# A change to a kernel

A Trainium2 kernel in Tile. Each change is traced through the code before it is run; then its result is given, and at the end why.

## The reference

~~~python
import math
import jax, jax.numpy as jnp
from jax import lax
import numpy as np
D_MODEL = 2048
BATCH = 1
SEQ = 256
DEPTH = 2
N_A_LAYERS = DEPTH // 2
N_B_LAYERS = DEPTH - N_A_LAYERS
RMS_EPS = 1e-6
E_A = D_MODEL
POOL_WINDOWS = (2, 4, 8, 16)
N_POOL_GROUPS = len(POOL_WINDOWS)
POOL_GROUP_DIM = E_A // N_POOL_GROUPS
HEAD_DIM = 128
HEADS_PER_GROUP = D_MODEL // HEAD_DIM
DILATED_PAIRS = ((128, 1), (512, 4), (2048, 16))
N_DIL_GROUPS = len(DILATED_PAIRS)
E_B = HEADS_PER_GROUP * HEAD_DIM
ROPE_THETA = 10000.0
NEG_INF = -1e30
kernel_name = "yoco_pool_dilated_hybrid"
def rmsnorm(x, g):
    xf = x.astype(jnp.float32)
    inv = lax.rsqrt(jnp.mean(xf * xf, axis=-1, keepdims=True) + RMS_EPS)
    return (xf * inv).astype(x.dtype) * g
def rope_tables(seq):
    inv_freq = 1.0 / (ROPE_THETA ** (jnp.arange(0, HEAD_DIM, 2, dtype=jnp.float32) / HEAD_DIM))
    ang = jnp.arange(seq, dtype=jnp.float32)[:, None] * inv_freq[None, :]
    return jnp.cos(ang), jnp.sin(ang)
def apply_rope(t, cos, sin):
    tf = t.astype(jnp.float32)
    t1, t2 = tf[..., : HEAD_DIM // 2], tf[..., HEAD_DIM // 2:]
    c, s = cos[None, :, None, :], sin[None, :, None, :]
    return jnp.concatenate([t1 * c - t2 * s, t2 * c + t1 * s], axis=-1).astype(t.dtype)
def multiscale_causal_pool(u):
    b, s, _ = u.shape
    u4 = u.reshape(b, s, N_POOL_GROUPS, POOL_GROUP_DIM)
    csum = jnp.cumsum(u4.astype(jnp.float32), axis=1)
    csum = jnp.concatenate([jnp.zeros_like(csum[:, :1]), csum], axis=1)
    win = jnp.asarray(POOL_WINDOWS, dtype=jnp.int32)
    t1 = jnp.arange(1, s + 1, dtype=jnp.int32)[:, None]
    lower = jnp.maximum(t1 - win[None, :], 0)
    c_lo = csum[:, lower, jnp.arange(N_POOL_GROUPS)[None, :], :]
    count = jnp.minimum(t1, win[None, :]).astype(jnp.float32)
    mean = (csum[:, 1:] - c_lo) / count[None, :, :, None]
    return (mean - u4.astype(jnp.float32)).astype(u.dtype)
def dilated_window_attention(q, k, v, window, dilation):
    b, s, h, hd = q.shape
    d = dilation
    nb = window // dilation
    m = s // d
    nblk = -(-m // nb)
    m_pad = nblk * nb
    def residues(t):
        return t.reshape(b, m, d, h, hd).transpose(0, 2, 3, 1, 4)
    qr, kr, vr = residues(q), residues(k), residues(v)
    qb = jnp.pad(qr, ((0, 0), (0, 0), (0, 0), (0, m_pad - m), (0, 0))).reshape(b, d, h, nblk, nb, hd)
    kv_pad = ((0, 0), (0, 0), (0, 0), (nb, m_pad - m), (0, 0))
    kp = jnp.pad(kr, kv_pad).reshape(b, d, h, nblk + 1, nb, hd)
    vp = jnp.pad(vr, kv_pad).reshape(b, d, h, nblk + 1, nb, hd)
    kb = jnp.concatenate([kp[:, :, :, :-1], kp[:, :, :, 1:]], axis=4)
    vb = jnp.concatenate([vp[:, :, :, :-1], vp[:, :, :, 1:]], axis=4)
    scores = jnp.einsum('bdhnqc,bdhnkc->bdhnqk', qb, kb).astype(jnp.float32) * (1.0 / math.sqrt(hd))
    r_idx = jnp.arange(nb)[:, None]
    c_idx = jnp.arange(2 * nb)[None, :]
    band = (c_idx >= r_idx) & (c_idx <= r_idx + nb)
    blk = jnp.arange(nblk)[:, None, None]
    mask = band[None] & (blk * nb + c_idx[None] >= nb)
    scores = jnp.where(mask[None, None, None], scores, NEG_INF)
    lse = jax.nn.logsumexp(scores, axis=-1)
    p = jnp.exp(scores - lse[..., None]).astype(v.dtype)
    out = jnp.einsum('bdhnqk,bdhnkc->bdhnqc', p, vb)
    out = out.reshape(b, d, h, m_pad, hd)[:, :, :, :m]
    lse = lse.reshape(b, d, h, m_pad)[:, :, :, :m]
    out = out.transpose(0, 3, 1, 2, 4).reshape(b, s, h, hd)
    lse = lse.transpose(0, 3, 1, 2).reshape(b, s, h)
    return out, lse
def setup_inputs(seed: int = 0) -> dict:
    key = jax.random.key(seed)
    ks = jax.random.split(key, 13)
    f32 = jnp.float32
    x = jax.random.normal(ks[0], (BATCH, SEQ, D_MODEL), f32)
    norm_a = 1.0 + 0.1 * jax.random.normal(ks[1], (N_A_LAYERS, D_MODEL), f32)
    w_in_a = jax.random.normal(ks[2], (N_A_LAYERS, D_MODEL, 2 * E_A), f32) * D_MODEL ** -0.5
    w_grp_a = jax.random.normal(ks[3], (N_A_LAYERS, N_POOL_GROUPS, POOL_GROUP_DIM, POOL_GROUP_DIM), f32) * POOL_GROUP_DIM ** -0.5
    scale_a = 1.0 + 0.1 * jax.random.normal(ks[4], (N_A_LAYERS, E_A), f32)
    w_out_a = jax.random.normal(ks[5], (N_A_LAYERS, E_A, D_MODEL), f32) * E_A ** -0.5
    norm_kv = 1.0 + 0.1 * jax.random.normal(ks[6], (D_MODEL,), f32)
    w_k = jax.random.normal(ks[7], (D_MODEL, E_B), f32) * D_MODEL ** -0.5
    w_v = jax.random.normal(ks[8], (D_MODEL, E_B), f32) * D_MODEL ** -0.5
    norm_b = 1.0 + 0.1 * jax.random.normal(ks[9], (N_B_LAYERS, D_MODEL), f32)
    w_in_b = jax.random.normal(ks[10], (N_B_LAYERS, D_MODEL, N_DIL_GROUPS * E_B + E_B), f32) * D_MODEL ** -0.5
    w_out_b = jax.random.normal(ks[11], (N_B_LAYERS, E_B, D_MODEL), f32) * E_B ** -0.5
    norm_f = 1.0 + 0.1 * jax.random.normal(ks[12], (D_MODEL,), f32)
    return {"x": x, "norm_a": norm_a, "w_in_a": w_in_a, "w_grp_a": w_grp_a, "scale_a": scale_a,
            "w_out_a": w_out_a, "norm_kv": norm_kv, "w_k": w_k, "w_v": w_v, "norm_b": norm_b,
            "w_in_b": w_in_b, "w_out_b": w_out_b, "norm_f": norm_f}
def reference(x, norm_a, w_in_a, w_grp_a, scale_a, w_out_a, norm_kv, w_k, w_v, norm_b, w_in_b, w_out_b, norm_f):
    b, s, _ = x.shape
    cos, sin = rope_tables(s)
    k_shared = None
    v_shared = None
    for layer in range(DEPTH):
        if layer < N_A_LAYERS:
            i = layer
            hdn = rmsnorm(x, norm_a[i])
            proj = hdn @ w_in_a[i]
            u, gate = proj[..., :E_A], proj[..., E_A:]
            pooled = multiscale_causal_pool(u)
            y = jnp.einsum('bsgc,gcd->bsgd', pooled, w_grp_a[i]).reshape(b, s, E_A) * scale_a[i]
            x = x + (y * jax.nn.silu(gate)) @ w_out_a[i]
            if layer == N_A_LAYERS - 1:
                kv_in = rmsnorm(x, norm_kv)
                k_shared = apply_rope((kv_in @ w_k).reshape(b, s, HEADS_PER_GROUP, HEAD_DIM), cos, sin)
                v_shared = (kv_in @ w_v).reshape(b, s, HEADS_PER_GROUP, HEAD_DIM)
        else:
            i = layer - N_A_LAYERS
            hdn = rmsnorm(x, norm_b[i])
            proj = hdn @ w_in_b[i]
            q_all = proj[..., : N_DIL_GROUPS * E_B].reshape(b, s, N_DIL_GROUPS, HEADS_PER_GROUP, HEAD_DIM)
            gate = proj[..., N_DIL_GROUPS * E_B:]
            outs = []
            lses = []
            for g, (window, dilation) in enumerate(DILATED_PAIRS):
                q = apply_rope(q_all[:, :, g], cos, sin)
                o_g, lse_g = dilated_window_attention(q, k_shared, v_shared, window, dilation)
                outs.append(o_g)
                lses.append(lse_g)
            alpha = jax.nn.softmax(jnp.stack(lses, axis=0), axis=0)
            merged = jnp.sum(alpha[..., None].astype(x.dtype) * jnp.stack(outs, axis=0), axis=0)
            merged = merged.reshape(b, s, E_B)
            x = x + (merged * jax.nn.silu(gate)) @ w_out_b[i]
    return rmsnorm(x, norm_f)
_drawn_inputs = setup_inputs
def setup_inputs(seed=0):
    import zlib
    import numpy as np
    out = dict(_drawn_inputs(seed))
    spreads = {}
    factors = {'norm_kv': 3.938, 'norm_b': 3.834}
    for name, (base, spread) in spreads.items():
        noise = np.random.default_rng([zlib.crc32(name.encode()), seed]).standard_normal(out[name].shape)
        drawn = base * np.exp(spread * noise) if base else spread * noise
        out[name] = __import__('jax').numpy.asarray(drawn.astype(out[name].dtype))
    for name, factor in factors.items():
        out[name] = (out[name] * factor).astype(out[name].dtype)
    return out
~~~

## The kernel

This version passes the check below.

~~~python
import math
from contextlib import ExitStack
import numpy as np
import concourse.bass as bass
import concourse.tile as tile
from concourse import mybir
from concourse._compat import with_exitstack
F32 = mybir.dt.float32
F32R = mybir.dt.float32r
AF = mybir.ActivationFunctionType
ALU = mybir.AluOpType
P = 128
D = 2048
S = 256
KT = D // P
NH = 16
HD = 128
WINDOWS = (2, 4, 8, 16)
DILATED = ((128, 1), (512, 4), (2048, 16))
THETA = 10000.0
EPS = 1e-6
CW = 1024
SPLIT_AHEAD = 3
SPLIT_BUFS = 4
RAW_BUFS = 4
SLOTS = 54
def _units(w, cols):
    k = w.shape[0] // P
    t = w[:, cols].reshape(k, P, -1, P).transpose(2, 1, 0, 3)
    n = t.shape[0]
    return t.reshape(n, P, k * P // CW, CW).transpose(0, 2, 1, 3).reshape(-1, P, CW)
def _wide(w, cols):
    k = w.shape[0] // P
    t = w[:, cols].reshape(k // 2, 2, P, 512).transpose(0, 2, 1, 3)
    return t.reshape(-1, P, CW)
def _pack_weights(w_in_a, w_grp_a, w_out_a, w_k, w_v, w_in_b, w_out_b):
    parts = []
    for g in range(4):
        u = slice(512 * g, 512 * g + 512)
        parts.append(_wide(w_in_a, u) if g == 0 else _units(w_in_a, u))
        parts.append(_units(w_in_a, slice(D + 512 * g, D + 512 * g + 512)))
        parts.append(_wide(w_grp_a[g], slice(0, 512)))
    parts.append(_units(w_out_a, slice(0, D)))
    parts.append(_units(w_k, slice(0, D)))
    for j in range(4):
        parts.append(_wide(w_v, slice(512 * j, 512 * j + 512)))
    parts.append(_units(w_in_b, slice(3 * D, 4 * D)))
    for h in range(NH):
        for g in range(3):
            at = g * D + h * HD
            parts.append(_units(w_in_b, slice(at, at + HD)))
    first = _units(w_out_b, slice(0, 3 * P))
    parts.append(first[0::2])
    parts.append(first[1::2])
    parts.append(_units(w_out_b, slice(3 * P, D)))
    return np.ascontiguousarray(np.concatenate(parts, 0))
def _consts():
    half = HD // 2
    inv_freq = (1.0 / (THETA ** (np.arange(0, HD, 2, dtype=np.float32) / np.float32(HD)))).astype(np.float32)
    ang = inv_freq[:, None] * np.arange(S, dtype=np.float32)[None, :]
    cos, sin = np.cos(ang).astype(np.float32), np.sin(ang).astype(np.float32)
    c = np.concatenate([cos, cos], 0)
    s = np.concatenate([-sin, sin], 0)
    q = np.arange(S)[:, None]
    k = np.arange(S)[None, :]
    masks = []
    for window, dil in DILATED:
        ok = (k <= q) & ((q - k) % dil == 0) & (q - k <= window)
        masks.append(np.where(ok, 0.0, -1e30).astype(np.float32))
    m0 = np.concatenate([m[:P, :P] for m in masks], 1)
    m1 = np.concatenate([m[P:, :] for m in masks], 1)
    late = np.ascontiguousarray(np.concatenate([c, s, m0, m1], 1))
    rc = np.concatenate([1.0 / np.minimum(np.arange(1, 17), w) for w in WINDOWS]).astype(np.float32)
    early = np.ascontiguousarray(
        np.concatenate([np.eye(P, dtype=np.float32), np.broadcast_to(rc, (P, 64))], 1)
    )
    return early, late
@with_exitstack
def build(ctx: ExitStack, tc, w, xT, vecs, early, late, outT):
    nc = tc.nc
    V, A, G, T, SY = nc.vector, nc.scalar, nc.gpsimd, nc.tensor, nc.sync
    n_chunks = w.shape[0]
    const = ctx.enter_context(tc.tile_pool(name="const", bufs=1))
    acts = ctx.enter_context(tc.tile_pool(name="acts", bufs=1))
    wp = ctx.enter_context(tc.tile_pool(name="wp", bufs=1))
    work = ctx.enter_context(tc.tile_pool(name="work", bufs=2))
    ps = ctx.enter_context(tc.tile_pool(name="ps", bufs=1, space=bass.MemoryType.PSUM))
    raw, hi, lo = {}, {}, {}
    state = {"dma": 0, "split": 0}
    def load_to(c):
        while state["dma"] < min(c, n_chunks):
            i = state["dma"]
            raw[i] = wp.tile([P, CW], F32, tag="raw", name=f"raw{i}", bufs=RAW_BUFS)
            SY.dma_start(raw[i], w[i])
            state["dma"] += 1
    def split_to(c):
        while state["split"] < min(c, n_chunks):
            i = state["split"]
            load_to(i + 1)
            hi[i] = wp.tile([P, CW], F32R, tag="hi", name=f"hi{i}", bufs=SPLIT_BUFS)
            lo[i] = wp.tile([P, CW], F32R, tag="lo", name=f"lo{i}", bufs=SPLIT_BUFS)
            A.activation(hi[i], raw[i], AF.Copy)
            V.tensor_tensor(lo[i], raw[i], hi[i].bitcast(F32), ALU.subtract)
            del raw[i]
            state["split"] += 1
            load_to(i + 1 + RAW_BUFS)
    def need(c):
        split_to(c + 1 + SPLIT_AHEAD)
    vec = const.tile([P, 5 * KT], F32, name="vec")
    SY.dma_start(vec, vecs)
    g_a, s_a, g_kv, g_b, g_f = (vec[:, i * KT:(i + 1) * KT] for i in range(5))
    x = []
    for k in range(KT):
        xk = acts.tile([P, S], F32, tag="x", name=f"x{k}", bufs=KT)
        x.append(xk)
    def load_x(k):
        SY.dma_start(x[k], xT[k * P:(k + 1) * P, :])
    early_t = const.tile([P, 192], F32, name="early_t")
    late_t = const.tile([P, 512 + 3 * P + 3 * S], F32, name="late_t")
    ident = early_t[:, :P]
    cosT, sinT = late_t[:, :S], late_t[:, S:2 * S]
    mask0 = late_t[:, 512:512 + 3 * P]
    mask1 = late_t[:, 512 + 3 * P:]
    ones = const.tile([P, P], F32, name="ones")
    G.memset(ones, 1.0)
    for k in range(4):
        load_x(k)
        load_to(k // 2 + 1)
    def slot(dtype, name):
        return acts.tile([P, S], dtype, tag="s", name=name, bufs=SLOTS)
    def unit_bank(name):
        return ps.tile([P, 512], F32, tag="unit", name=name, bufs=3)
    def mm3(out, wh, wl, xs, first, last):
        xh, xl = xs
        T.matmul(out, wh, xh, start=first, stop=False)
        T.matmul(out, wh, xl, start=False, stop=False)
        T.matmul(out, wl, xh, start=False, stop=last)
    def chunk_mm(bank, c, xs, k0, ks, last_k=KT - 1):
        for k in ks:
            at = (k - k0) * P
            mm3(bank[:, :S], hi[c][:, at:at + P], lo[c][:, at:at + P], xs[k], k == 0, k == last_k)
    pos = {"c": 0}
    def unit(name, xs):
        bank = unit_bank(name)
        for j in range(2):
            c = pos["c"]
            need(c)
            chunk_mm(bank, c, xs, 8 * j, range(8 * j, 8 * j + 8))
            pos["c"] += 1
        return bank
    def split_x(tag, k, src, scale=None):
        if tag == "xs":
            t = acts.tile([P, 2 * S], F32R, tag=tag, name=f"{tag}{k}_{state['split']}", bufs=KT + 2)
            h, l = t[:, :S], t[:, S:]
        else:
            h, l = slot(F32R, f"{tag}h{k}"), slot(F32R, f"{tag}l{k}")
        if scale is None:
            A.activation(h, src, AF.Copy)
            V.tensor_tensor(l, src, h.bitcast(F32), ALU.subtract)
        else:
            A.activation(h, src, AF.Copy, scale=scale)
            V.scalar_tensor_tensor(l, src, scale, h.bitcast(F32), ALU.mult, ALU.subtract)
        return h, l
    def add_square(acc, src, first):
        sq = work.tile([P, S], F32, tag="sq", name="sq")
        if first:
            A.activation(acc, src, AF.Square)
        else:
            A.activation(sq, src, AF.Square)
            G.tensor_tensor(acc, acc, sq, ALU.add)
    def rms_columns(acc, name):
        b = ps.tile([P, 512], F32, tag="tp", name=f"col_{name}", bufs=1)
        for t in range(2):
            T.matmul(b[:, t:t + 1], acc[:, t * P:(t + 1) * P], ones[:, :1], start=True, stop=True)
        ms = const.tile([P, 2], F32, name=f"ms_{name}")
        V.tensor_scalar(ms, b[:, :2], 1.0 / D, EPS, ALU.mult, ALU.add)
        y = const.tile([P, 2], F32, name=f"y_{name}")
        tmp = const.tile([P, 2], F32, name=f"tmp_{name}")
        A.activation(tmp, ms, AF.Sqrt)
        V.reciprocal(y, tmp)
        V.tensor_tensor(tmp, y, y, ALU.mult)
        V.tensor_tensor(tmp, tmp, ms, ALU.mult)
        V.tensor_scalar(tmp, tmp, -0.5, 1.5, ALU.mult, ALU.add)
        V.tensor_tensor(y, y, tmp, ALU.mult)
        dg = work.tile([P, 2, P], F32, tag="dg", name=f"dg_{name}", bufs=1)
        for t in range(2):
            V.tensor_scalar(dg[:, t, :], ident, y[:, t:t + 1], None, ALU.mult)
        return y, dg
    def rms_broadcast(dg, name):
        b = ps.tile([P, 512], F32, tag="tp", name=f"bc_{name}", bufs=1)
        for t in range(2):
            T.matmul(b[:, t * P:(t + 1) * P], ones, dg[:, t, :], start=True, stop=True)
        return b[:, :S]
    acc_a = const.tile([P, S], F32, name="acc_a")
    xs = []
    first_banks = [ps.tile([P, 512], F32, tag=t, name=f"ub{i}", bufs=b)
                   for i, (t, b) in enumerate((("unit", 3), ("unit", 3), ("unit", 3), ("av", 1)))]
    for k in range(KT):
        xs.append(split_x("xs", k, x[k], g_a[:, k:k + 1]))
        add_square(acc_a, x[k], k == 0)
        if k % 2 == 0:
            need_c = k // 2
            split_to(need_c + 1)
        c = k // 2
        for n in range(4):
            at = (k % 2) * 512 + n * P
            mm3(first_banks[n][:, :S], hi[c][:, at:at + P], lo[c][:, at:at + P], xs[k], k == 0, k == KT - 1)
        if k + 4 < KT:
            load_x(k + 4)
            load_to((k + 4) // 2 + 1)
        if k == 8:
            SY.dma_start(early_t, early)
    pos["c"] = 8
    need(8)
    y_a, dg_a = rms_columns(acc_a, "a")
    inv_a = const.tile([P, S], F32, name="inv_a")
    ps_inv_a = rms_broadcast(dg_a, "a")
    V.tensor_copy(inv_a, ps_inv_a)
    pads = []
    for j in range(3):
        t = const.tile([P, 16 + S], F32, name=f"pad{j}")
        G.memset(t[:, :16], 0.0)
        pads.append(t)
    def pool_unit(bank, g, n):
        win = WINDOWS[g]
        V.tensor_tensor(pads[0][:, 16:], bank[:, :S], inv_a, ALU.mult)
        cur, step, at = pads[0], 1, 1
        while step < win:
            nxt = pads[at]
            V.tensor_tensor(nxt[:, 16:], cur[:, 16:], cur[:, 16 - step:16 + S - step], ALU.add)
            cur, at, step = nxt, 3 - at, step * 2
        u = pads[0][:, 16:]
        d = work.tile([P, S], F32, tag="pd", name="pd")
        V.scalar_tensor_tensor(d, cur[:, 16:], 1.0 / win, u, ALU.mult, ALU.subtract)
        V.tensor_tensor(d[:, :win], cur[:, 16:16 + win], early_t[:, P + 16 * g:P + 16 * g + win], ALU.mult)
        V.tensor_tensor(d[:, :win], d[:, :win], u[:, :win], ALU.subtract)
        return split_x("pl", f"{g}_{n}", d)
    zs = []
    for g in range(4):
        pooled, gates = [], []
        for n in range(4):
            bank = first_banks[n] if g == 0 else unit(f"u{g}_{n}", xs)
            pooled.append(pool_unit(bank, g, n))
        for n in range(4):
            bank = unit(f"ga{g}_{n}", xs)
            sg = slot(F32, f"sga{g}_{n}")
            V.tensor_tensor(sg, bank[:, :S], inv_a, ALU.mult)
            A.activation(sg, sg, AF.Silu)
            gates.append(sg)
        c = pos["c"]
        need(c)
        need(c + 1)
        for n in range(4):
            bank = unit_bank(f"y{g}_{n}")
            for k in range(4):
                at = (k % 2) * 512 + n * P
                cc = c + k // 2
                mm3(bank[:, :S], hi[cc][:, at:at + P], lo[cc][:, at:at + P], pooled[k], k == 0, k == 3)
            kz = 4 * g + n
            z = work.tile([P, S], F32, tag="zf", name="zf")
            V.scalar_tensor_tensor(z, bank[:, :S], s_a[:, kz:kz + 1], gates[n], ALU.mult, ALU.mult)
            zs.append(split_x("zs", kz, z))
        pos["c"] += 2
        if g == 0:
            SY.dma_start(late_t, late)
    acc_1 = const.tile([P, S], F32, name="acc_1")
    xkv = []
    for n in range(KT):
        bank = unit(f"xa{n}", zs)
        V.tensor_tensor(x[n], bank[:, :S], x[n], ALU.add)
        xkv.append(split_x("xs", n, x[n], g_kv[:, n:n + 1]))
        add_square(acc_1, x[n], n == 0)
    ci = const.tile([P, S], F32, name="ci")
    si = const.tile([P, S], F32, name="si")
    def rope(bank, out):
        sw = work.tile([P, S], F32, tag="sw", name="sw")
        A.activation(sw[:64], bank[64:, :S], AF.Copy)
        A.activation(sw[64:], bank[:64, :S], AF.Copy)
        V.tensor_tensor(out, bank[:, :S], ci, ALU.mult)
        V.tensor_tensor(sw, sw, si, ALU.mult)
        V.tensor_tensor(out, out, sw, ALU.add)
    kT = []
    banks = []
    inv_1 = const.tile([P, S], F32, name="inv_1")
    for h in range(NH):
        banks.append(unit(f"k{h}", xkv))
        if h == 0:
            y_1, dg_1 = rms_columns(acc_1, "1")
            continue
        if h == 1:
            b = rms_broadcast(dg_1, "1")
            V.tensor_tensor(ci, b, cosT, ALU.mult)
            V.tensor_tensor(si, b, sinT, ALU.mult)
            A.activation(inv_1, b, AF.Copy)
        while banks:
            t = slot(F32, f"kT{len(kT)}")
            rope(banks.pop(0), t)
            kT.append(t)
    vt = [[], []]
    xb = []
    for j in range(4):
        b2 = [unit_bank(f"v{j}_{t}") for t in range(2)]
        for k in range(KT):
            c = pos["c"] + k // 2
            if k % 2 == 0:
                need(c)
            wh = hi[c][:, (k % 2) * 512:(k % 2) * 512 + 512]
            wl = lo[c][:, (k % 2) * 512:(k % 2) * 512 + 512]
            for t in range(2):
                xh, xl = (part[:, t * P:(t + 1) * P] for part in xkv[k])
                T.matmul(b2[t], xh, wh, start=k == 0, stop=False)
                T.matmul(b2[t], xh, wl, start=False, stop=False)
                T.matmul(b2[t], xl, wh, start=False, stop=k == KT - 1)
            if j == 3:
                xb.append(split_x("xs", k, x[k], g_b[:, k:k + 1]))
        pos["c"] += 8
        for t in range(2):
            for half in range(2):
                v = slot(F32, f"vt{j}_{t}_{half}")
                A.activation(v, b2[t][:, half * S:half * S + S], AF.Copy, scale=y_1[:, t:t + 1])
                vt[t].append(v)
    gates = []
    for h in range(NH):
        bank = unit(f"gb{h}", xb)
        sg = slot(F32, f"sgb{h}")
        V.tensor_tensor(sg, bank[:, :S], inv_1, ALU.mult)
        A.activation(sg, sg, AF.Silu)
        gates.append(sg)
    q, sc, pm, pt, zb = {}, {}, {}, {}, {}
    qscale = 1.0 / math.sqrt(HD)
    def scores(h, g):
        if g == 0:
            sc[h] = (ps.tile([P, 512], F32, tag="sc0", name=f"sc0_{h}", bufs=1),
                     ps.tile([P, 1024], F32, tag="sc1", name=f"sc1_{h}", bufs=1))
        a, b = sc[h]
        T.matmul(a[:, g * P:(g + 1) * P], q[h, g][:, :P], kT[h][:, :P], start=True, stop=True)
        T.matmul(b[:, g * S:(g + 1) * S], q[h, g][:, P:], kT[h], start=True, stop=True)
    def softmax(h):
        out = []
        for t, (b, mask, n) in enumerate(((sc[h][0], mask0, P), (sc[h][1], mask1, S))):
            e = work.tile([P, 3, n], F32, tag=f"e{t}", name="e")
            nm = work.tile([P, 1], F32, tag="nm", name="nm", bufs=4)
            sm = work.tile([P, 1], F32, tag="sm", name="sm", bufs=4)
            r = work.tile([P, 1], F32, tag="r", name="r", bufs=4)
            V.tensor_tensor_reduce(e, b[:, :3 * n].rearrange("p (g k) -> p g k", g=3),
                                   mask.rearrange("p (g k) -> p g k", g=3),
                                   -qscale, 3e38, ALU.add, ALU.min, accum_out=nm)
            A.activation(e, e, AF.Exp, bias=nm, scale=-1.0, accum_out=sm)
            V.reciprocal(r, sm)
            p = e[:, 0]
            V.tensor_tensor(p, p, e[:, 1], ALU.add)
            V.tensor_tensor(p, p, e[:, 2], ALU.add)
            V.tensor_scalar(p, p, r, None, ALU.mult)
            out.append(p)
        pm[h] = out
    def transposes(h):
        b = ps.tile([P, 512], F32, tag="tp", name=f"pt{h}", bufs=1)
        p0, p1 = pm.pop(h)
        T.transpose(b[:, :P], p0, ident)
        T.transpose(b[:, P:2 * P], p1[:, :P], ident)
        T.transpose(b[:, 2 * P:3 * P], p1[:, P:], ident)
        pt[h] = work.tile([P, 3 * P], F32, tag="pt", name="pt")
        A.activation(pt[h], b[:, :3 * P], AF.Copy)
    def values(h):
        b = ps.tile([P, 512], F32, tag="av", name=f"av{h}", bufs=1)
        at = slice((h % 2) * P, (h % 2) * P + P)
        p = pt.pop(h)
        T.matmul(b[:, :S], vt[0][h // 2][:, at], p[:, :S], start=True, stop=False)
        T.matmul(b[:, P:S], vt[1][h // 2][:, at], p[:, S:], start=False, stop=True)
        z = work.tile([P, S], F32, tag="zf", name="zf")
        V.tensor_tensor(z, b[:, :S], gates[h], ALU.mult)
        zb[h] = split_x("zs", h, z)
    def after(u):
        if u >= 1 and u - 1 < 3 * NH:
            scores((u - 1) // 3, (u - 1) % 3)
            if (u - 1) % 3 == 2:
                softmax((u - 1) // 3)
        if u % 3 == 2 and u // 3 >= 1:
            transposes(u // 3 - 1)
        if u % 3 == 0 and u // 3 >= 2:
            values(u // 3 - 2)
    for u in range(3 * NH):
        h, g = divmod(u, 3)
        bank = unit(f"q{h}_{g}", xb)
        q[h, g] = work.tile([P, S], F32, tag="q", name="q", bufs=4)
        rope(bank, q[h, g])
        after(u)
    acc_2 = const.tile([P, S], F32, name="acc_2")
    def residual(n, bank):
        V.tensor_tensor(x[n], bank[:, :S], x[n], ALU.add)
        add_square(acc_2, x[n], n == 0)
    b3 = [unit_bank(f"xb{n}") for n in range(3)]
    c0 = pos["c"]
    for n in range(3):
        need(c0 + n)
        chunk_mm(b3[n], c0 + n, zb, 0, range(8))
        after(3 * NH + n)
    for n in range(3):
        need(c0 + 3 + n)
        chunk_mm(b3[n], c0 + 3 + n, zb, 8, range(8, 14))
        if n == 1:
            values(NH - 1)
    for n in range(3):
        chunk_mm(b3[n], c0 + 3 + n, zb, 8, range(14, 16))
        residual(n, b3[n])
    pos["c"] += 6
    for n in range(3, KT):
        residual(n, unit(f"xb{n}", zb))
    y_2, dg_2 = rms_columns(acc_2, "2")
    b = rms_broadcast(dg_2, "2")
    for n in range(KT):
        V.scalar_tensor_tensor(x[n], x[n], g_f[:, n:n + 1], b, ALU.mult, ALU.mult)
        SY.dma_start(outT[n * P:(n + 1) * P, :], x[n])
def kernel(x, norm_a, w_in_a, w_grp_a, scale_a, w_out_a, norm_kv, w_k, w_v, norm_b, w_in_b, w_out_b, norm_f):
    import concourse.bacc as bacc
    from concourse.bass_utils import run_bass_kernel_spmd
    w = _pack_weights(w_in_a[0], w_grp_a[0], w_out_a[0], w_k, w_v, w_in_b[0], w_out_b[0])
    xT = np.ascontiguousarray(x[0].T)
    vecs = np.ascontiguousarray(np.concatenate(
        [v.reshape(KT, P).T for v in (norm_a[0], scale_a[0], norm_kv, norm_b[0], norm_f)], 1))
    early, late = _consts()
    arrays = {"w_dram": w, "xT_dram": xT, "vecs_dram": vecs, "early_dram": early, "late_dram": late}
    nc = bacc.Bacc("TRN2", target_bir_lowering=False, num_devices=1)
    args = [nc.dram_tensor(n, a.shape, mybir.dt.from_np(a.dtype), kind="ExternalInput").ap()
            for n, a in arrays.items()]
    out = nc.dram_tensor("out_dram", (D, S), F32, kind="ExternalOutput").ap()
    with tile.TileContext(nc) as tc:
        build(tc, *args, out)
    r = run_bass_kernel_spmd(nc, [arrays], core_ids=[0])
    return np.ascontiguousarray(r.results[0]["out_dram"].T).reshape(1, S, D)
~~~

## The check

Each version is built for the chip and then run in the instruction-level simulator with its race detector on. The run must end, and the outputs must be finite and agree with the reference within bounds. A version can fail by a data race, a semaphore race, a deadlock, NaN or inf, wrong values, a read of memory that it has not written, or a refusal by the build. The simulator fills memory that was never written with NaN and refuses most reads of bytes that still belong to an earlier tile. Tile gives a tile its slot at its first write; tiles of one tag take their slots in the order in which the code first writes them, while other ready work may be reordered; a deadlock over slots is found when the kernel is built.

## Change 1, to the kernel above

~~~diff
--- before.py
+++ after.py
@@ -23,12 +23,11 @@
 SPLIT_AHEAD = 3
 SPLIT_BUFS = 4
 RAW_BUFS = 4
-SLOTS = 54
+SLOTS = 33
 def _units(w, cols):
     k = w.shape[0] // P
-    t = w[:, cols].reshape(k, P, -1, P).transpose(2, 1, 0, 3)
-    n = t.shape[0]
-    return t.reshape(n, P, k * P // CW, CW).transpose(0, 2, 1, 3).reshape(-1, P, CW)
+    t = w[:, cols].reshape(k, P, -1, P).transpose(2, 0, 1, 3)
+    return t.reshape(-1, CW // P, P, P).transpose(0, 2, 1, 3).reshape(-1, P, CW)
 def _wide(w, cols):
     k = w.shape[0] // P
     t = w[:, cols].reshape(k // 2, 2, P, 512).transpose(0, 2, 1, 3)
@@ -38,8 +37,16 @@
     for g in range(4):
         u = slice(512 * g, 512 * g + 512)
         parts.append(_wide(w_in_a, u) if g == 0 else _units(w_in_a, u))
-        parts.append(_units(w_in_a, slice(D + 512 * g, D + 512 * g + 512)))
-        parts.append(_wide(w_grp_a[g], slice(0, 512)))
+        gate = _units(w_in_a, slice(D + 512 * g, D + 512 * g + 512))
+        if g == 0:
+            parts.append(gate)
+            continue
+        y = _units(w_grp_a[g - 1], slice(0, 512))
+        if g < 3:
+            parts += [gate[:4], y[:1], gate[4:], y[1:]]
+        else:
+            y3 = _units(w_grp_a[3], slice(0, 512))
+            parts += [gate[:2], y[:1], gate[2:4], y[1:], gate[4:6], y3[:1], gate[6:], y3[1:]]
     parts.append(_units(w_out_a, slice(0, D)))
     parts.append(_units(w_k, slice(0, D)))
     for j in range(4):
@@ -86,92 +93,105 @@
     work = ctx.enter_context(tc.tile_pool(name="work", bufs=2))
     ps = ctx.enter_context(tc.tile_pool(name="ps", bufs=1, space=bass.MemoryType.PSUM))
     raw, hi, lo = {}, {}, {}
-    state = {"dma": 0, "split": 0}
+    state = {"dma": 0, "split": 0, "use": 0}
+    half = CW // 2
     def load_to(c):
         while state["dma"] < min(c, n_chunks):
             i = state["dma"]
             raw[i] = wp.tile([P, CW], F32, tag="raw", name=f"raw{i}", bufs=RAW_BUFS)
-            SY.dma_start(raw[i], w[i])
+            if i == 0:
+                SY.dma_start(raw[i][:, :half], w[i][:, :half])
+                load_x(0)
+                SY.dma_start(raw[i][:, half:], w[i][:, half:])
+            else:
+                SY.dma_start(raw[i], w[i])
             state["dma"] += 1
     def split_to(c):
-        while state["split"] < min(c, n_chunks):
+        while state["split"] < min(c, state["use"] + SPLIT_BUFS, n_chunks):
             i = state["split"]
             load_to(i + 1)
             hi[i] = wp.tile([P, CW], F32R, tag="hi", name=f"hi{i}", bufs=SPLIT_BUFS)
             lo[i] = wp.tile([P, CW], F32R, tag="lo", name=f"lo{i}", bufs=SPLIT_BUFS)
-            A.activation(hi[i], raw[i], AF.Copy)
-            V.tensor_tensor(lo[i], raw[i], hi[i].bitcast(F32), ALU.subtract)
+            for at in (slice(0, half), slice(half, CW)) if i == 0 else (slice(0, CW),):
+                A.activation(hi[i][:, at], raw[i][:, at], AF.Copy)
+                V.tensor_tensor(lo[i][:, at], raw[i][:, at], hi[i][:, at].bitcast(F32), ALU.subtract)
             del raw[i]
             state["split"] += 1
-            load_to(i + 1 + RAW_BUFS)
     def need(c):
         split_to(c + 1 + SPLIT_AHEAD)
+        load_to(c + 1 + SPLIT_AHEAD + RAW_BUFS)
     vec = const.tile([P, 5 * KT], F32, name="vec")
-    SY.dma_start(vec, vecs)
+    A.dma_start(vec, vecs)
     g_a, s_a, g_kv, g_b, g_f = (vec[:, i * KT:(i + 1) * KT] for i in range(5))
-    x = []
-    for k in range(KT):
-        xk = acts.tile([P, S], F32, tag="x", name=f"x{k}", bufs=KT)
-        x.append(xk)
+    x_all = acts.tile([P, KT, S], F32, name="x_all")
+    x = [x_all[:, k, :] for k in range(KT)]
     def load_x(k):
         SY.dma_start(x[k], xT[k * P:(k + 1) * P, :])
     early_t = const.tile([P, 192], F32, name="early_t")
     late_t = const.tile([P, 512 + 3 * P + 3 * S], F32, name="late_t")
     ident = early_t[:, :P]
-    cosT, sinT = late_t[:, :S], late_t[:, S:2 * S]
+    ci, si = late_t[:, :S], late_t[:, S:2 * S]
     mask0 = late_t[:, 512:512 + 3 * P]
     mask1 = late_t[:, 512 + 3 * P:]
     ones = const.tile([P, P], F32, name="ones")
     G.memset(ones, 1.0)
-    for k in range(4):
-        load_x(k)
-        load_to(k // 2 + 1)
-    def slot(dtype, name):
-        return acts.tile([P, S], dtype, tag="s", name=name, bufs=SLOTS)
-    def unit_bank(name):
-        return ps.tile([P, 512], F32, tag="unit", name=name, bufs=3)
-    def mm3(out, wh, wl, xs, first, last):
-        xh, xl = xs
-        T.matmul(out, wh, xh, start=first, stop=False)
-        T.matmul(out, wh, xl, start=False, stop=False)
-        T.matmul(out, wl, xh, start=False, stop=last)
-    def chunk_mm(bank, c, xs, k0, ks, last_k=KT - 1):
+    acc = const.tile([P, S], F32, name="acc")
+    inv = const.tile([P, S], F32, name="inv")
+    load_to(1)
+    load_x(1)
+    load_to(2)
+    load_x(2)
+    load_x(3)
+    def slot(shape, dtype, name):
+        return acts.tile([P, *shape], dtype, tag="s", name=name, bufs=SLOTS)
+    def bank_of(name, tag="unit"):
+        return ps.tile([P, 2, S], F32, tag=tag, name=name, bufs=3 if tag == "unit" else 1)
+    def mm_h(bank, wh, xk, first):
+        T.matmul(bank, wh, xk, start=first, stop=False)
+    def mm_l(bank, wl, xk, last):
+        T.matmul(bank[:, 1], wl, xk[:, 0], start=False, stop=last)
+    def chunk_mm(bank, c, xs, k0, ks):
         for k in ks:
             at = (k - k0) * P
-            mm3(bank[:, :S], hi[c][:, at:at + P], lo[c][:, at:at + P], xs[k], k == 0, k == last_k)
-    pos = {"c": 0}
+            mm_h(bank, hi[c][:, at:at + P], xs[k], k == 0)
+            mm_l(bank, lo[c][:, at:at + P], xs[k], k == KT - 1)
     def unit(name, xs):
-        bank = unit_bank(name)
+        bank = bank_of(name)
         for j in range(2):
-            c = pos["c"]
+            c = state["use"]
             need(c)
             chunk_mm(bank, c, xs, 8 * j, range(8 * j, 8 * j + 8))
-            pos["c"] += 1
+            state["use"] += 1
         return bank
-    def split_x(tag, k, src, scale=None):
-        if tag == "xs":
-            t = acts.tile([P, 2 * S], F32R, tag=tag, name=f"{tag}{k}_{state['split']}", bufs=KT + 2)
-            h, l = t[:, :S], t[:, S:]
-        else:
-            h, l = slot(F32R, f"{tag}h{k}"), slot(F32R, f"{tag}l{k}")
+    def total(bank):
+        t = work.tile([P, S], F32, tag="tot", name="tot", bufs=3)
+        A.activation(t, bank[:, 1], AF.Copy)
+        V.tensor_tensor(t, bank[:, 0], t, ALU.add)
+        return t
+    def split_x(t, src, scale=None):
+        h, l = t[:, 0], t[:, 1]
         if scale is None:
             A.activation(h, src, AF.Copy)
             V.tensor_tensor(l, src, h.bitcast(F32), ALU.subtract)
         else:
             A.activation(h, src, AF.Copy, scale=scale)
             V.scalar_tensor_tensor(l, src, scale, h.bitcast(F32), ALU.mult, ALU.subtract)
-        return h, l
-    def add_square(acc, src, first):
-        sq = work.tile([P, S], F32, tag="sq", name="sq")
+        return t
+    def xs_tile(name):
+        return acts.tile([P, 2, S], F32R, tag="xs", name=name, bufs=KT + 1)
+    def add_square(src, first):
         if first:
             A.activation(acc, src, AF.Square)
         else:
+            sq = work.tile([P, S], F32, tag="sq", name="sq")
             A.activation(sq, src, AF.Square)
             G.tensor_tensor(acc, acc, sq, ALU.add)
-    def rms_columns(acc, name):
-        b = ps.tile([P, 512], F32, tag="tp", name=f"col_{name}", bufs=1)
+    def rms_columns(name, parts):
+        b = bank_of(f"col_{name}", "tp")[:, 0]
         for t in range(2):
-            T.matmul(b[:, t:t + 1], acc[:, t * P:(t + 1) * P], ones[:, :1], start=True, stop=True)
+            for i, part in enumerate(parts):
+                T.matmul(b[:, t:t + 1], part[:, t * P:(t + 1) * P], ones[:, :1],
+                         start=i == 0, stop=i == len(parts) - 1)
         ms = const.tile([P, 2], F32, name=f"ms_{name}")
         V.tensor_scalar(ms, b[:, :2], 1.0 / D, EPS, ALU.mult, ALU.add)
         y = const.tile([P, 2], F32, name=f"y_{name}")
@@ -187,159 +207,192 @@
             V.tensor_scalar(dg[:, t, :], ident, y[:, t:t + 1], None, ALU.mult)
         return y, dg
     def rms_broadcast(dg, name):
-        b = ps.tile([P, 512], F32, tag="tp", name=f"bc_{name}", bufs=1)
+        b = bank_of(f"bc_{name}", "tp")[:, 0]
         for t in range(2):
             T.matmul(b[:, t * P:(t + 1) * P], ones, dg[:, t, :], start=True, stop=True)
-        return b[:, :S]
-    acc_a = const.tile([P, S], F32, name="acc_a")
-    xs = []
-    first_banks = [ps.tile([P, 512], F32, tag=t, name=f"ub{i}", bufs=b)
-                   for i, (t, b) in enumerate((("unit", 3), ("unit", 3), ("unit", 3), ("av", 1)))]
-    for k in range(KT):
-        xs.append(split_x("xs", k, x[k], g_a[:, k:k + 1]))
-        add_square(acc_a, x[k], k == 0)
-        if k % 2 == 0:
-            need_c = k // 2
-            split_to(need_c + 1)
-        c = k // 2
-        for n in range(4):
-            at = (k % 2) * 512 + n * P
-            mm3(first_banks[n][:, :S], hi[c][:, at:at + P], lo[c][:, at:at + P], xs[k], k == 0, k == KT - 1)
-        if k + 4 < KT:
-            load_x(k + 4)
-            load_to((k + 4) // 2 + 1)
-        if k == 8:
-            SY.dma_start(early_t, early)
-    pos["c"] = 8
-    need(8)
-    y_a, dg_a = rms_columns(acc_a, "a")
-    inv_a = const.tile([P, S], F32, name="inv_a")
-    ps_inv_a = rms_broadcast(dg_a, "a")
-    V.tensor_copy(inv_a, ps_inv_a)
+        return b
     pads = []
     for j in range(3):
-        t = const.tile([P, 16 + S], F32, name=f"pad{j}")
+        t = slot([16 + S], F32, f"pad{j}")
         G.memset(t[:, :16], 0.0)
         pads.append(t)
     def pool_unit(bank, g, n):
         win = WINDOWS[g]
-        V.tensor_tensor(pads[0][:, 16:], bank[:, :S], inv_a, ALU.mult)
+        V.tensor_tensor(pads[0][:, 16:], total(bank), inv, ALU.mult)
         cur, step, at = pads[0], 1, 1
         while step < win:
             nxt = pads[at]
             V.tensor_tensor(nxt[:, 16:], cur[:, 16:], cur[:, 16 - step:16 + S - step], ALU.add)
             cur, at, step = nxt, 3 - at, step * 2
         u = pads[0][:, 16:]
-        d = work.tile([P, S], F32, tag="pd", name="pd")
+        d = work.tile([P, S], F32, tag="zf", name="pd")
         V.scalar_tensor_tensor(d, cur[:, 16:], 1.0 / win, u, ALU.mult, ALU.subtract)
         V.tensor_tensor(d[:, :win], cur[:, 16:16 + win], early_t[:, P + 16 * g:P + 16 * g + win], ALU.mult)
         V.tensor_tensor(d[:, :win], d[:, :win], u[:, :win], ALU.subtract)
-        return split_x("pl", f"{g}_{n}", d)
-    zs = []
-    for g in range(4):
-        pooled, gates = [], []
+        return split_x(slot([2, S], F32R, f"pool{g}_{n}"), d)
+    def gate_unit(bank, out):
+        V.tensor_tensor(out, total(bank), inv, ALU.mult)
+        A.activation(out, out, AF.Silu)
+    xs = []
+    sc1 = ps.tile([P, 4, S], F32, tag="sc1", name="first", bufs=1)
+    first = [bank_of("first_av", "av"), bank_of("first_sc0", "sc0"), sc1[:, :2], sc1[:, 2:]]
+    for k in range(KT):
+        c = k // 2
+        if k == 0:
+            split_to(1)
+        xs.append(split_x(xs_tile(f"xs{k}"), x[k], g_a[:, k:k + 1]))
+        if k % 2 == 0:
+            state["use"] = c
+            split_to(c + 2)
+            load_to(c + 4)
+        add_square(x[k], k == 0)
+        at = (k % 2) * 512
         for n in range(4):
-            bank = first_banks[n] if g == 0 else unit(f"u{g}_{n}", xs)
-            pooled.append(pool_unit(bank, g, n))
+            mm_h(first[n], hi[c][:, at + n * P:at + n * P + P], xs[k], k == 0)
         for n in range(4):
-            bank = unit(f"ga{g}_{n}", xs)
-            sg = slot(F32, f"sga{g}_{n}")
-            V.tensor_tensor(sg, bank[:, :S], inv_a, ALU.mult)
-            A.activation(sg, sg, AF.Silu)
-            gates.append(sg)
-        c = pos["c"]
+            mm_l(first[n], lo[c][:, at + n * P:at + n * P + P], xs[k], k == KT - 1)
+        if k + 4 < KT:
+            load_x(k + 4)
+        if k == 10:
+            SY.dma_start(early_t, early)
+    state["use"] = 8
+    pooled, gates, zs = {}, {}, []
+    def u_units(g):
+        for n in range(4):
+            pooled[g, n] = pool_unit(unit(f"u{g}_{n}", xs), g, n)
+    def gate_tile(g, n):
+        pair = slot([2, S], F32, f"sga{g}_{n}") if n % 2 == 0 else gates[g, n - 1][0]
+        gates[g, n] = pair, pair[:, n % 2]
+        return pair[:, n % 2]
+    def group_units(g, n0):
+        c = state["use"]
         need(c)
-        need(c + 1)
-        for n in range(4):
-            bank = unit_bank(f"y{g}_{n}")
+        for n in (n0, n0 + 1):
+            bank = bank_of(f"y{g}_{n}")
             for k in range(4):
-                at = (k % 2) * 512 + n * P
-                cc = c + k // 2
-                mm3(bank[:, :S], hi[cc][:, at:at + P], lo[cc][:, at:at + P], pooled[k], k == 0, k == 3)
+                at = (n % 2) * 512 + k * P
+                mm_h(bank, hi[c][:, at:at + P], pooled[g, k], k == 0)
+                mm_l(bank, lo[c][:, at:at + P], pooled[g, k], k == 3)
             kz = 4 * g + n
             z = work.tile([P, S], F32, tag="zf", name="zf")
-            V.scalar_tensor_tensor(z, bank[:, :S], s_a[:, kz:kz + 1], gates[n], ALU.mult, ALU.mult)
-            zs.append(split_x("zs", kz, z))
-        pos["c"] += 2
-        if g == 0:
-            SY.dma_start(late_t, late)
-    acc_1 = const.tile([P, S], F32, name="acc_1")
+            V.scalar_tensor_tensor(z, total(bank), s_a[:, kz:kz + 1], gates[g, n][1], ALU.mult, ALU.mult)
+            zs.append(split_x(slot([2, S], F32R, f"zs{kz}"), z))
+        state["use"] += 1
+    banks = []
+    for n in range(3):
+        banks.append(unit(f"ga0_{n}", xs))
+        if n == 0:
+            y_a, dg = rms_columns("a", [acc])
+        if n == 1:
+            A.activation(inv, rms_broadcast(dg, "a"), AF.Copy)
+    gate_unit(banks[0], gate_tile(0, 0))
+    gate_unit(banks[1], gate_tile(0, 1))
+    bank = unit("ga0_3", xs)
+    pooled[0, 0] = pool_unit(first[0], 0, 0)
+    gate_unit(banks[2], gate_tile(0, 2))
+    pooled[0, 1] = pool_unit(first[1], 0, 1)
+    gate_unit(bank, gate_tile(0, 3))
+    pooled[0, 2] = pool_unit(first[2], 0, 2)
+    pooled[0, 3] = pool_unit(first[3], 0, 3)
+    SY.dma_start(late_t, late)
+    for g in range(1, 4):
+        u_units(g)
+        for n in range(4):
+            gate_unit(unit(f"ga{g}_{n}", xs), gate_tile(g, n))
+            if g < 3:
+                if n % 2 == 1:
+                    group_units(g - 1, n - 1)
+            else:
+                group_units(2 + n // 2, 2 * (n % 2))
+    def residual(n, bank):
+        V.tensor_tensor(x[n], bank[:, 0], x[n], ALU.add)
+        V.tensor_tensor(x[n], bank[:, 1], x[n], ALU.add)
     xkv = []
     for n in range(KT):
-        bank = unit(f"xa{n}", zs)
-        V.tensor_tensor(x[n], bank[:, :S], x[n], ALU.add)
-        xkv.append(split_x("xs", n, x[n], g_kv[:, n:n + 1]))
-        add_square(acc_1, x[n], n == 0)
-    ci = const.tile([P, S], F32, name="ci")
-    si = const.tile([P, S], F32, name="si")
+        residual(n, unit(f"xa{n}", zs))
+        xkv.append(split_x(xs_tile(f"xkv{n}"), x[n], g_kv[:, n:n + 1]))
+        add_square(x[n], n == 0)
     def rope(bank, out):
+        t = total(bank)
         sw = work.tile([P, S], F32, tag="sw", name="sw")
-        A.activation(sw[:64], bank[64:, :S], AF.Copy)
-        A.activation(sw[64:], bank[:64, :S], AF.Copy)
-        V.tensor_tensor(out, bank[:, :S], ci, ALU.mult)
+        A.activation(sw[:64], t[64:], AF.Copy)
+        A.activation(sw[64:], t[:64], AF.Copy)
+        V.tensor_tensor(out, t, ci, ALU.mult)
         V.tensor_tensor(sw, sw, si, ALU.mult)
         V.tensor_tensor(out, out, sw, ALU.add)
     kT = []
     banks = []
-    inv_1 = const.tile([P, S], F32, name="inv_1")
+    def k_tile(bank):
+        t = work.tile([P, S], F32, tag="zf", name="kf")
+        rope(bank, t)
+        kT.append(split_x(slot([2, S], F32R, f"kT{len(kT)}"), t))
     for h in range(NH):
         banks.append(unit(f"k{h}", xkv))
         if h == 0:
-            y_1, dg_1 = rms_columns(acc_1, "1")
+            y_1, dg = rms_columns("1", [acc])
             continue
         if h == 1:
-            b = rms_broadcast(dg_1, "1")
-            V.tensor_tensor(ci, b, cosT, ALU.mult)
-            V.tensor_tensor(si, b, sinT, ALU.mult)
-            A.activation(inv_1, b, AF.Copy)
+            b = rms_broadcast(dg, "1")
+            V.tensor_tensor(ci, b, ci, ALU.mult)
+            V.tensor_tensor(si, b, si, ALU.mult)
+            A.activation(inv, b, AF.Copy)
         while banks:
-            t = slot(F32, f"kT{len(kT)}")
-            rope(banks.pop(0), t)
-            kT.append(t)
+            k_tile(banks.pop(0))
     vt = [[], []]
     xb = []
     for j in range(4):
-        b2 = [unit_bank(f"v{j}_{t}") for t in range(2)]
+        b2 = [bank_of(f"v{j}_{t}").rearrange("p a b -> p (a b)") for t in range(2)]
         for k in range(KT):
-            c = pos["c"] + k // 2
             if k % 2 == 0:
+                c = state["use"]
                 need(c)
             wh = hi[c][:, (k % 2) * 512:(k % 2) * 512 + 512]
             wl = lo[c][:, (k % 2) * 512:(k % 2) * 512 + 512]
             for t in range(2):
-                xh, xl = (part[:, t * P:(t + 1) * P] for part in xkv[k])
+                xh, xl = (xkv[k][:, i, t * P:(t + 1) * P] for i in range(2))
                 T.matmul(b2[t], xh, wh, start=k == 0, stop=False)
                 T.matmul(b2[t], xh, wl, start=False, stop=False)
                 T.matmul(b2[t], xl, wh, start=False, stop=k == KT - 1)
             if j == 3:
-                xb.append(split_x("xs", k, x[k], g_b[:, k:k + 1]))
-        pos["c"] += 8
+                xb.append(split_x(xs_tile(f"xb{k}"), x[k], g_b[:, k:k + 1]))
+            state["use"] += k % 2
         for t in range(2):
-            for half in range(2):
-                v = slot(F32, f"vt{j}_{t}_{half}")
-                A.activation(v, b2[t][:, half * S:half * S + S], AF.Copy, scale=y_1[:, t:t + 1])
-                vt[t].append(v)
-    gates = []
+            v = slot([512], F32, f"vt{j}_{t}")
+            A.activation(v, b2[t], AF.Copy, scale=y_1[:, t:t + 1])
+            vt[t].append(v)
+    sg = []
     for h in range(NH):
         bank = unit(f"gb{h}", xb)
-        sg = slot(F32, f"sgb{h}")
-        V.tensor_tensor(sg, bank[:, :S], inv_1, ALU.mult)
-        A.activation(sg, sg, AF.Silu)
-        gates.append(sg)
-    q, sc, pm, pt, zb = {}, {}, {}, {}, {}
+        if h % 2 == 0:
+            pair = slot([2, S], F32, f"sgb{h}")
+        sg.append(pair[:, h % 2])
+        gate_unit(bank, sg[h])
+    q, qs, k0, sc, pm, pt, zb = {}, {}, {}, {}, {}, {}, {}
     qscale = 1.0 / math.sqrt(HD)
+    def queries(h, g, bank):
+        q[h, g] = work.tile([P, S], F32, tag="q", name="q", bufs=3)
+        rope(bank, q[h, g])
+        t = qs[h, g] = work.tile([P, 2, P], F32R, tag="qs", name="qs", bufs=3)
+        A.activation(t[:, 0], q[h, g][:, P:], AF.Copy)
+        V.tensor_tensor(t[:, 1], q[h, g][:, P:], t[:, 0].bitcast(F32), ALU.subtract)
+        if g == 0:
+            k0[h] = work.tile([P, P], F32, tag="k0", name="k0")
+            V.tensor_tensor(k0[h], kT[h][:, 0, :P].bitcast(F32), kT[h][:, 1, :P].bitcast(F32), ALU.add)
     def scores(h, g):
         if g == 0:
             sc[h] = (ps.tile([P, 512], F32, tag="sc0", name=f"sc0_{h}", bufs=1),
                      ps.tile([P, 1024], F32, tag="sc1", name=f"sc1_{h}", bufs=1))
         a, b = sc[h]
-        T.matmul(a[:, g * P:(g + 1) * P], q[h, g][:, :P], kT[h][:, :P], start=True, stop=True)
-        T.matmul(b[:, g * S:(g + 1) * S], q[h, g][:, P:], kT[h], start=True, stop=True)
+        T.matmul(a[:, g * P:(g + 1) * P], q[h, g][:, :P], k0[h], start=True, stop=True)
+        out = b[:, g * S:(g + 1) * S]
+        T.matmul(out, qs[h, g][:, 0], kT[h][:, 0], start=True, stop=False)
+        T.matmul(out, qs[h, g][:, 0], kT[h][:, 1], start=False, stop=False)
+        T.matmul(out, qs[h, g][:, 1], kT[h][:, 0], start=False, stop=True)
     def softmax(h):
         out = []
         for t, (b, mask, n) in enumerate(((sc[h][0], mask0, P), (sc[h][1], mask1, S))):
+            nm = work.tile([P, 1], F32, tag="nm", name="nm", bufs=4)
             e = work.tile([P, 3, n], F32, tag=f"e{t}", name="e")
-            nm = work.tile([P, 1], F32, tag="nm", name="nm", bufs=4)
             sm = work.tile([P, 1], F32, tag="sm", name="sm", bufs=4)
             r = work.tile([P, 1], F32, tag="r", name="r", bufs=4)
             V.tensor_tensor_reduce(e, b[:, :3 * n].rearrange("p (g k) -> p g k", g=3),
@@ -362,14 +415,14 @@
         pt[h] = work.tile([P, 3 * P], F32, tag="pt", name="pt")
         A.activation(pt[h], b[:, :3 * P], AF.Copy)
     def values(h):
-        b = ps.tile([P, 512], F32, tag="av", name=f"av{h}", bufs=1)
-        at = slice((h % 2) * P, (h % 2) * P + P)
+        b = bank_of(f"av{h}", "av")[:, 0]
+        at = slice((h % 4) * P, (h % 4) * P + P)
         p = pt.pop(h)
-        T.matmul(b[:, :S], vt[0][h // 2][:, at], p[:, :S], start=True, stop=False)
-        T.matmul(b[:, P:S], vt[1][h // 2][:, at], p[:, S:], start=False, stop=True)
+        T.matmul(b, vt[0][h // 4][:, at], p[:, :S], start=True, stop=False)
+        T.matmul(b[:, P:], vt[1][h // 4][:, at], p[:, S:], start=False, stop=True)
         z = work.tile([P, S], F32, tag="zf", name="zf")
-        V.tensor_tensor(z, b[:, :S], gates[h], ALU.mult)
-        zb[h] = split_x("zs", h, z)
+        V.tensor_tensor(z, b, sg[h], ALU.mult)
+        zb[h] = split_x(slot([2, S], F32R, f"zb{h}"), z)
     def after(u):
         if u >= 1 and u - 1 < 3 * NH:
             scores((u - 1) // 3, (u - 1) % 3)
@@ -381,20 +434,25 @@
             values(u // 3 - 2)
     for u in range(3 * NH):
         h, g = divmod(u, 3)
-        bank = unit(f"q{h}_{g}", xb)
-        q[h, g] = work.tile([P, S], F32, tag="q", name="q", bufs=4)
-        rope(bank, q[h, g])
+        queries(h, g, unit(f"q{h}_{g}", xb))
         after(u)
-    acc_2 = const.tile([P, S], F32, name="acc_2")
-    def residual(n, bank):
-        V.tensor_tensor(x[n], bank[:, :S], x[n], ALU.add)
-        add_square(acc_2, x[n], n == 0)
-    b3 = [unit_bank(f"xb{n}") for n in range(3)]
-    c0 = pos["c"]
+    def last(n, bank):
+        residual(n, bank)
+        if n < KT - 1:
+            add_square(x[n], n == 0)
+        else:
+            A.activation(sq_last, x[n], AF.Square)
+        A.activation(x[n], x[n], AF.Copy, scale=g_f[:, n:n + 1])
+    sq_last = const.tile([P, S], F32, name="sq_last")
+    b3 = [bank_of(f"xb{n}") for n in range(3)]
+    c0 = state["use"]
     for n in range(3):
         need(c0 + n)
         chunk_mm(b3[n], c0 + n, zb, 0, range(8))
+        state["use"] += 1
         after(3 * NH + n)
+    warm = const.tile([P, 1], F32, name="warm")
+    A.activation(warm, ones[:, :1], AF.Sqrt)
     for n in range(3):
         need(c0 + 3 + n)
         chunk_mm(b3[n], c0 + 3 + n, zb, 8, range(8, 14))
@@ -402,15 +460,19 @@
             values(NH - 1)
     for n in range(3):
         chunk_mm(b3[n], c0 + 3 + n, zb, 8, range(14, 16))
-        residual(n, b3[n])
-    pos["c"] += 6
+        last(n, b3[n])
+        state["use"] += 1
     for n in range(3, KT):
-        residual(n, unit(f"xb{n}", zb))
-    y_2, dg_2 = rms_columns(acc_2, "2")
-    b = rms_broadcast(dg_2, "2")
-    for n in range(KT):
-        V.scalar_tensor_tensor(x[n], x[n], g_f[:, n:n + 1], b, ALU.mult, ALU.mult)
-        SY.dma_start(outT[n * P:(n + 1) * P, :], x[n])
+        last(n, unit(f"xb{n}", zb))
+    y_2, dg = rms_columns("2", [acc, sq_last])
+    b = rms_broadcast(dg, "2")
+    A.activation(inv, b, AF.Copy)
+    for eng, bc, tiles in ((V, b, ((0, 4), (4, 8), (8, 11))), (G, inv, ((11, 14), (14, 16)))):
+        for n0, n1 in tiles:
+            eng.tensor_tensor(x_all[:, n0:n1], x_all[:, n0:n1],
+                              bc[:, None, :].to_broadcast([P, n1 - n0, S]), ALU.mult)
+            q_ = SY if eng is V else A
+            q_.dma_start(outT[n0 * P:n1 * P, :].rearrange("(n p) s -> p n s", p=P), x_all[:, n0:n1])
 def kernel(x, norm_a, w_in_a, w_grp_a, scale_a, w_out_a, norm_kv, w_k, w_v, norm_b, w_in_b, w_out_b, norm_f):
     import concourse.bacc as bacc
     from concourse.bass_utils import run_bass_kernel_spmd
~~~

### Trace

1. Diff in order:
 - `SLOTS` 54→33; `_units` re-laid; `_pack_weights` interleaves gate and group chunks.
 - `split_to` is bounded by `state["use"]`, and `need` calls `load_to` after it; chunk 0 comes in halves; `vec` loads from the scalar queue.
 - `x` becomes views of `x_all`; `ci`/`si` alias `late_t`; one `acc`, one `inv`.
 - `bank_of` gives [P,2,S]; `mm_h`/`mm_l` replace `mm3`; `total` adds the halves; `xs` bufs 18→17; pads join tag `s`.
 - First loop uses banks av, sc0, sc1; `group_units` are delayed by a group.
 - `kT`, `vt`, `sg`, `zb` take 2 KiB slots; `qs` and `k0` are new.
 - The tail scales x early, adds `sq_last` and `warm`, and divides the output between V and G.

2. Weight layout. For 16 k-tiles, (n,k,P,P) reshaped by 8 gives chunks 2n and 2n+1, as before. For `w_grp`, k=4 and n=4, so a chunk holds two n of four k each. The reader uses `at = (n % 2) * 512 + k * P`: n=1, k=3 gives 896, the last 128 columns. This agrees.

3. Chunk order. g=0: 8 wide, 8 gate; the code runs the first loop on 0..7 and then four `ga0` units. g=1: 8 u chunks, `gate[:4]`, `y[:1]`, `gate[4:]`, `y[1:]`; the code calls `group_units(0,0)` after n=1 and `group_units(0,2)` after n=3. g=3: calls are (2,0), (2,2), (3,0), (3,2) after each gate unit, matching y, y, y3, y3. At (3,0), gates 3,0 and 3,1 exist and `u_units(3)` is done. `zs` is appended 0..15 in order.

4. Arithmetic. `mm_h` gives half 0 = wh·xh and half 1 = wh·xl; `mm_l` adds wl·xh to half 1. The first `mm_h` starts the whole 2 KiB bank, and `mm_l` follows it on the same bank. Does a start clear another group's bits? The four first-loop outputs occupy four banks: av, sc0, and each half of sc1. The Trainium skill's PSUM page confines the cleared region to one bank, so none is disturbed. In half 0 `last_mm` is never set, but on the chip that flag has no effect by the same page. 512 columns is the limit, met exactly.

5. Chunk buffers. First loop k=0: split 0, then use=0, split to 2, load to 4: raw 2,3 live. k=14: use=7, split to 9, load to 11. A middle unit at c: split through c+3, with c−1's matmuls already written; raw c+4..c+7, four slots. The v loop increments use after odd k. Fine.

6. Tail chunks: `need(c0+5)` runs with use=c0+3. Split stops at c0+7, but `load_to(c0+13)` makes raw c0+7..c0+12, six against four slots. Is this a deadlock? The load of c0+11 waits for the split of c0+7, written later. That split needs raw c0+7, already loaded, and hi c0+3's release, which follows its k=14,15 matmuls and therefore `values(15)`. None of these needs the held loads or anything queued behind them on sync. Other ready work may move past the load, so no cycle forms.

7. Slots in tag `s`. Pool stage at g=3: pads 3, pooled 8, gate pairs 4, zs 8 rising to 16; even adding all is 31. Next: zs 16 and kT 16, 32. Attention: kT 16 + vt 8 + sg 8 = 32, so `zb0` takes the 33rd. `values(h)` is called at u=3h+6, just after `scores(h+1,2)`; kT 0..h+1 have had all reads written. `zb[1]` can take kT0's place. At h=15 every kT is dead. No cycle.

8. Other rotations. xs 17: `xb[0]` takes the spare slot, `xb[1]` replaces xkv 0, whose j=3 matmuls precede it. For `xkv`, all old xs reads precede. Unit banks: three are held by ga0_0..2; two gate units are written before ga0_3. k0 has two buffers: `queries(h+1,0)` precedes `scores(h,2)`, so in the written order two are live. q and qs, three each, are read one unit later.

9. SBUF bytes. s: 33×2048 = 67584. x_all 16384. xs 17×2048 = 34816. wp 12×4096 = 49152. const: 320+768+6656+512+1024+1024+1024, nine small at 32 and warm 32 = 11648. work: tot 3072, sq 2048, dg 1024, zf 2048, sw 2048, q 3072, qs 3072, k0 1024, small 384, e 9216, pt 3072 = 30080. Sum 209664 against about 208 KiB, the SBUF page's usable size: about 3,200 bytes left. PSUM: 3+1+1+2+1 = 8 banks.

10. Reads before writes. Load order is raw0 first half, x0, second half, x1, raw1, x2, x3; `load_x(k+4)` covers to 15. `early_t` arrives at k=10, before `rms_columns("a")`. Pads' first 16 columns are memset and the rest is written before each read. `late_t` is loaded before h=1 rewrites ci and si in place, and `k_tile` ropes only afterwards. `inv` is rewritten after every stage-A gate. `acc` restarts with a Square at n=0, after its matmul readers in program order.

11. Attention. `qs` and `kT` are both F32R; three products give hi·hi, hi·lo, lo·hi. `k0` adds both halves in F32 against F32 q. g=1's start in g=0's bank falls after g=0 completes and leaves data. `vt[t][h//4]` with `(h%4)*P` selects head h. `values(15)` writes zb15 before range(14,16).

12. Tail. `add_square` reads x[n] before the in-place g_f scale; n=15 goes to `sq_last`, summed by a two-matmul group per column. V multiplies x_all 0..10 by PSUM b, one PSUM input; G multiplies 11..15 by SBUF `inv`, so it touches no PSUM. The five output DMAs cover all 16 tiles. `total` and `residual` also read PSUM once per instruction. `warm` reads the memset ones.

13. Weighing: no certain or possible fault emerged. The riskiest new access is `zb[1]`'s first write into a full 33-slot tag, closed by `scores(0,2)`, the last read of kT0, coming at u=3, before `values(1)` at u=9. Next is the overlong raw prefetch, which has no return edge. A pass is expected; the remaining doubt is the narrow SBUF margin and builder acceptance of the broadcast views.

Verdict before the run: it passes the check (chance of passing: 83 in 100).

### Result

The version passed the check.

## Why change 1 passed

A near version gave wrong values:

~~~text
output 0 (1, 256, 2048): relative error 1.295e+00 (under 2e-2 is asked for); farthest at (0, 251, 1831): -2.8020243644714355 for 4.3296003341674805
~~~

From that version to this one (the hunks that bear on the fault; 7 others are left out):

~~~diff
--- before.py
+++ after.py
@@ -39,6 +38,14 @@
         u = slice(512 * g, 512 * g + 512)
         parts.append(_wide(w_in_a, u) if g == 0 else _units(w_in_a, u))
-        parts.append(_units(w_in_a, slice(D + 512 * g, D + 512 * g + 512)))
-        parts.append(_wide(w_grp_a[g], slice(0, 512)))
+        gate = _units(w_in_a, slice(D + 512 * g, D + 512 * g + 512))
+        if g == 0:
+            parts.append(gate)
+            continue
+        y = _units(w_grp_a[g - 1], slice(0, 512))
+        if g < 3:
+            parts += [gate[:4], y[:1], gate[4:], y[1:]]
+        else:
+            y3 = _units(w_grp_a[3], slice(0, 512))
+            parts += [gate[:2], y[:1], gate[2:4], y[1:], gate[4:6], y3[:1], gate[6:], y3[1:]]
     parts.append(_units(w_out_a, slice(0, D)))
     parts.append(_units(w_k, slice(0, D)))
@@ -257,20 +265,18 @@
         gates[g, n] = pair, pair[:, n % 2]
         return pair[:, n % 2]
-    def group_units(g):
+    def group_units(g, n0):
         c = state["use"]
         need(c)
-        need(c + 1)
-        for n in range(4):
+        for n in (n0, n0 + 1):
             bank = bank_of(f"y{g}_{n}")
             for k in range(4):
-                at = (k % 2) * 512 + n * P
-                cc = c + k // 2
-                mm_h(bank, hi[cc][:, at:at + P], pooled[g, k], k == 0)
-                mm_l(bank, lo[cc][:, at:at + P], pooled[g, k], k == 3)
+                at = (n % 2) * 512 + k * P
+                mm_h(bank, hi[c][:, at:at + P], pooled[g, k], k == 0)
+                mm_l(bank, lo[c][:, at:at + P], pooled[g, k], k == 3)
             kz = 4 * g + n
             z = work.tile([P, S], F32, tag="zf", name="zf")
             V.scalar_tensor_tensor(z, total(bank), s_a[:, kz:kz + 1], gates[g, n][1], ALU.mult, ALU.mult)
             zs.append(split_x(slot([2, S], F32R, f"zs{kz}"), z))
-        state["use"] += 2
+        state["use"] += 1
     banks = []
     for n in range(3):
@@ -292,8 +298,11 @@
     for g in range(1, 4):
         u_units(g)
-        group_units(g - 1)
         for n in range(4):
             gate_unit(unit(f"ga{g}_{n}", xs), gate_tile(g, n))
-    group_units(3)
+            if g < 3:
+                if n % 2 == 1:
+                    group_units(g - 1, n - 1)
+            else:
+                group_units(2 + n // 2, 2 * (n % 2))
     def residual(n, bank):
         V.tensor_tensor(x[n], bank[:, 0], x[n], ALU.add)
~~~

It could most easily break where the host's chunk order must equal the order in which `need(c)` consumes. The code decides this. Nothing names a chunk: `state["use"]` only counts.

With group work delayed, `u_units(1)` follows `ga0_3` at chunk 16. The passing `_pack_weights` appends only `gate` for g=0 and then `continue`s, so u1 stands at 16 to 23. `parts += [gate[:4], y[:1], gate[4:], y[1:]]` matches `group_units(g - 1, n - 1)` after every second gate unit.

The near version delayed the group work too (`u_units(g)`, then `group_units(g - 1)`), yet still packed `_wide(w_grp_a[g], slice(0, 512))` straight after its own gate chunks. Counted: 16 and 17 held group 0's weights and 18 to 25 u1, but `u_units(1)` read 16 to 23 and `group_units(0)` read 24 and 25. The slip recurs at 34 and 52. The gate chunks and the last group's 70 and 71 stayed aligned, so sizes and counts agreed and nothing could be refused.

That fits the message: finite values, relative error 1.295. The printed hunks also re-lay the group chunks, from `_wide` to `_units`, with the reader's `at` changed to match, and call `group_units` between gate units. Either layout agrees with its own reader, so this is not the fault. Seven hunks are not printed, and no run separates them.

The trace in hindsight. The forecast was right. Step 3 decided it: it set the packed order against the calls for g=0, 1 and 3, and step 2 checked the layout inside a chunk. Recounted and holding: 31, 32 and 33 slots, six raw chunks wanted against four, 209664 bytes with about 3,200 left, eight banks. Step 13 ranked `zb[1]` and the prefetch as riskiest; the near run puts the chunk order first, which step 3 had closed. Step 6's "no cycle forms" rested on ready work being reordered. The result settles that doubt, the SBUF margin and the builder's acceptance of the broadcast views; a simulator pass settles nothing about the chip.

To carry over. When a change delays or interleaves stages that draw weights from one counted stream, number the packed chunks and the consumed chunks side by side through the first moved stage; equal totals and shapes do not show that the orders agree.
